# A change to a kernel

A Trainium2 kernel in Tile for eight cores. Each change is traced through the code before it is run; then its result is given, and at the end why.

## The inputs

From the reference program:

~~~python
D_MODEL = 1024
BATCH = 1
SEQ = 512
DEPTH = 1
GRID_W = 64
CTX_LEN = 256
HEAD_DIM = 64
N_HEADS = 16
N_KV_HEADS = 4
GROUP = N_HEADS // N_KV_HEADS
ATTN_W = N_HEADS * HEAD_DIM
KV_W = N_KV_HEADS * HEAD_DIM
WINDOW = 128
ATTN_BLOCK = 128
ATTN_SCALE = HEAD_DIM ** -0.5
ROPE_BASE = 10000.0
ROPE_PAIRS = HEAD_DIM // 4
POOL_WINDOWS = (2, 4, 8, 16)
N_POOL_GROUPS = len(POOL_WINDOWS)
POOL_W = D_MODEL
POOL_GROUP_W = POOL_W // N_POOL_GROUPS
IN_W = ATTN_W + 2 * KV_W + POOL_W + 2 * D_MODEL
SPLIT_POINTS = (ATTN_W, ATTN_W + KV_W, ATTN_W + 2 * KV_W,
                ATTN_W + 2 * KV_W + POOL_W, ATTN_W + 2 * KV_W + POOL_W + D_MODEL)
N_EXPERTS = 32
TOP_K = 4
D_FF = D_MODEL
SWIGLU_ALPHA = 1.702
SWIGLU_LIMIT = 7.0
EXPERT_BLOCK = 128
NORM_EPS = 1e-5
NEG_INF = -1e30
kernel_name = 'hybrid_dit_gqa_pool_moe_block'
_drawn_inputs = setup_float32
def setup_float32(seed: int = 0) -> dict:
    key = jax.random.key(0)
    ks = jax.random.split(key, 24)
    def nrm(k, shape, scale):
        return jax.random.normal(k, shape, jnp.float32) * scale
    D = D_MODEL
    return {
        'x': nrm(ks[0], (BATCH, SEQ, D), 1.0),
        'c': nrm(ks[1], (BATCH, D), 1.0),
        'ctx': nrm(ks[2], (BATCH, CTX_LEN, D), 1.0),
        'c_ctx': nrm(ks[3], (D,), 1.0),
        'w_ada': nrm(ks[4], (DEPTH, D, 6 * D), 0.5 * D ** -0.5),
        'b_ada': nrm(ks[5], (DEPTH, 6 * D), 0.02),
        'norm1_g': 1.0 + nrm(ks[6], (DEPTH, D), 0.02),
        'norm2_g': 1.0 + nrm(ks[7], (DEPTH, D), 0.02),
        'w_in': nrm(ks[8], (DEPTH, D, IN_W), D ** -0.5),
        'b_in': nrm(ks[9], (DEPTH, IN_W), 0.02),
        'attn_sink': nrm(ks[10], (DEPTH, N_HEADS), 0.5),
        'w_pool': nrm(ks[11], (DEPTH, N_POOL_GROUPS, POOL_GROUP_W, POOL_GROUP_W), POOL_GROUP_W ** -0.5),
        'pool_scale': 1.0 + nrm(ks[12], (DEPTH, POOL_W), 0.02),
        'w_attn_br': nrm(ks[13], (DEPTH, ATTN_W, D), ATTN_W ** -0.5),
        'w_pool_br': nrm(ks[14], (DEPTH, POOL_W, D), POOL_W ** -0.5),
        'w_out': nrm(ks[15], (DEPTH, D, D), D ** -0.5),
        'w_router': nrm(ks[16], (DEPTH, D, N_EXPERTS), D ** -0.5),
        'b_router': nrm(ks[17], (DEPTH, N_EXPERTS), 0.01),
        'w_gu': nrm(ks[18], (DEPTH, N_EXPERTS, D, 2 * D_FF), D ** -0.5),
        'b_gu': nrm(ks[19], (DEPTH, N_EXPERTS, 2 * D_FF), 0.02),
        'w_down': nrm(ks[20], (DEPTH, N_EXPERTS, D_FF, D), D_FF ** -0.5),
        'b_down': nrm(ks[21], (DEPTH, N_EXPERTS, D), 0.02),
        'final_g': 1.0 + nrm(ks[22], (D,), 0.02),
    }
def setup_float32(seed=0):
    import zlib
    import numpy as np
    out = dict(_drawn_inputs(seed))
    spreads = {}
    factors = {'ctx': 3.335,
     'norm1_g': 8.0,
     'norm2_g': 19.682,
     'b_in': 6.552,
     'attn_sink': 8.0,
     'pool_scale': 7.963,
     'b_router': 48.84,
     'b_gu': 42.091,
     'b_down': 64.0,
     'final_g': 8.326}
    for name, (base, spread) in spreads.items():
        noise = np.random.default_rng([zlib.crc32(name.encode()), seed]).standard_normal(out[name].shape)
        drawn = base * np.exp(spread * noise) if base else spread * noise
        out[name] = __import__('jax').numpy.asarray(drawn.astype(out[name].dtype))
    for name, factor in factors.items():
        out[name] = (out[name] * factor).astype(out[name].dtype)
    return out
def setup_inputs():
    return {k: jnp.asarray(v).astype(jnp.bfloat16) for k, v in setup_float32(0).items()}
~~~

## The kernel

This version passes the check below. Parts that the changes do not touch are left out, as marked.

~~~python
import numpy as np
import ml_dtypes
import concourse.bass as bass
import concourse.tile as tile
from concourse import mybir
bf = mybir.dt.bfloat16
f32 = mybir.dt.float32
AF = mybir.ActivationFunctionType
ALU = mybir.AluOpType
AX = mybir.AxisListType
CORES8 = ("core_a", "core_b", "hbm")
D = 1024
SEQ = 512
C = 96
NE = 4
SCALE = 64.0 ** -0.5
EPS = 1e-5
WINDOW_NS = 1400
def input_shard_spec():
    return {
        "w_attn_br": (None, None, CORES8),
        "w_pool_br": (None, None, CORES8),
# ... lines 23 to 25 left out
        "attn_sink": (None, CORES8),
        "w_gu": (None, CORES8, None, None),
        "b_gu": (None, CORES8, None),
        "w_down": (None, CORES8, None, None),
        "b_down": (None, CORES8, None),
    }
def _consts():
    n = 128
    i = np.arange(n)
    ident = np.eye(n, dtype=np.float32)
    rot = np.zeros((n, n), np.float32)
    for m in range(n):
        if (m % 32) < 16:
            rot[m + 16, m] = -1.0
        else:
            rot[m - 16, m] = 1.0
    t = np.arange(SEQ)
    row = (t // 64).astype(np.float32)
    col = (t % 64).astype(np.float32)
    inv = 10000.0 ** (-np.arange(16, dtype=np.float32) / 16)
    ang = np.zeros((64, SEQ), np.float32)
    for d in range(64):
        ang[d] = (row if d < 32 else col) * inv[d % 16]
# ... lines 49 to 53 left out
    ustrict = (i[:, None] < i[None, :]).astype(np.float32)
    ones = np.ones((n, n), np.float32)
    iota = np.tile(np.arange(C, dtype=np.float32)[None, :], (n, 1))
    a = np.concatenate([ident, ones, left, right, ustrict, iota], 1)
    f = np.concatenate([rot, cos, sin], 1).astype(np.float32)
    pool = np.zeros((4, n, 5, n), np.float32)
    for g, w in enumerate((2, 4, 8, 16)):
        h = w // 2
        B = np.zeros((SEQ, SEQ), np.float64)
        for tt in range(SEQ):
            lo, hi = max(tt - h, 0), min(tt + h, SEQ)
            B[tt, lo:hi] = 1.0 / (hi - lo)
            B[tt, tt] -= 1.0
        BT = B.T
        blk = lambda s, d_: BT[s * n:(s + 1) * n, d_ * n:(d_ + 1) * n]
        for j, (s, d_) in enumerate([(1, 1), (0, 0), (3, 3), (0, 1), (2, 1)]):
            pool[g, :, j, :] = blk(s, d_)
    c = lambda v: np.ascontiguousarray(v).astype(ml_dtypes.bfloat16)
    return c(a), np.ascontiguousarray(f), c(pool.reshape(4, n, 5 * n))
def kernel(tc, ins, outs):
    nc = tc.nc
    V, S, G, T = nc.vector, nc.scalar, nc.gpsimd, nc.tensor
# ... lines 76 to 80 left out
    GROUPS = [list(range(8))]
    SYNC = mybir.DependencyInfo(mybir.DependencyClass.Sync, mybir.DependencyReason.DATA)
    with (
        tc.tile_pool(name="per", bufs=1) as per,
        tc.tile_pool(name="ring", bufs=6) as ring,
        tc.tile_pool(name="ps", bufs=4, space=bass.MemoryType.PSUM) as ps,
        tc.tile_pool(name="ps2", bufs=2, space=bass.MemoryType.PSUM) as ps2,
    ):
        def bank(shape, dt=f32):
            return ps.tile(shape, dt, tag="b", name="b")
        def rsqrt(o, v, tmp):
            yi = o.bitcast(mybir.dt.int32)
            V.tensor_scalar(yi, v.bitcast(mybir.dt.int32), 1, None, ALU.arith_shift_right)
            V.tensor_scalar(yi, yi, -1.0, 1597463007.0, ALU.mult, ALU.add)
            for _ in range(2):
                V.scalar_tensor_tensor(tmp, o, -0.5, o, ALU.mult, ALU.mult)
                V.tensor_tensor(tmp, tmp, v, ALU.mult)
                V.scalar_tensor_tensor(o, tmp, 1.5, o, ALU.add, ALU.mult)
        def bank2(shape, dt=f32):
            return ps2.tile(shape, dt, tag="b2", name="b2")
        CA = per.tile([128, 128 * 5 + C], bf, name="CA")
        ident, ones, ML, MR, US = (CA[:, i * 128:(i + 1) * 128] for i in range(5))
        IOTA = CA[:, 640:640 + C]
        am_all = per.tile([128, 16, 512], bf, name="am_all")
        attn_all, merged_all = am_all[:, 0:8, :], am_all[:, 8:16, :]
        pool_all = per.tile([128, 8, 512], bf, name="pool_all")
        out_all = am_all[0:64].rearrange("p (r h) f -> p r (h f)", h=2)
        modA = per.tile([128, 8, 2, 2], f32, name="modA")
        modB = per.tile([128, 8, 4], f32, name="modB")
        st_all = per.tile([128, 8, 132], f32, name="st_all")
        x1_all = per.tile([128, 8, 64], f32, name="x1_all")
        cols = per.tile([128, 73], f32, name="cols")
        bgu = per.tile([128, 64], f32, name="bgu")
        bdn = per.tile([128, 1024], bf, name="bdn")
        x1T = per.tile([128, 512], f32, name="x1T")
        PW = per.tile([C, NE, 512], bf, name="PW")
        xg = per.tile([128, NE, 8, C], bf, name="xg")
        modx = per.tile([128, 4, 8], f32, name="modx")
        wq = []
        def chained_load(out, in_, ns):
            d = nc.sync.dma_start(out=out, in_=in_)
            after = 0
            for prev, pns in reversed(wq):
                if after >= WINDOW_NS:
                    tc.add_manual_dep(d.ins, prev.ins.name, SYNC, reason="stream window")
                    break
                after += pns
            wq.append((d, ns))
            return d
        nch = [0]
        late_pool = [None]
        def chunk(shape):
            i = nch[0]
            nch[0] += 1
            pool = ring if i < 6 or 14 <= i < 20 else late_pool[0]
            return pool.tile(shape, bf, tag="w", name="w")
        def load_expert(e):
            wg = ins["w_gu"][0, e].rearrange("(k p) f -> p k f", p=128)
            wd = ins["w_down"][0, e].rearrange("(k p) f -> p k f", p=128)
            parts = []
            for src, n in ((wg, 0), (wg, 2), (wg, 1), (wg, 3), (wd, 0), (wd, 1)):
                w = chunk([128, 8, 512])
                for z in range(4):
                    chained_load(w[:, 2 * z:2 * z + 2, :], src[:, 2 * z:2 * z + 2, n * 512:(n + 1) * 512], 795)
                parts.append(w)
            return parts
        cc_cm = tc.collective(
            replica_groups=GROUPS,
# ... lines 149 to 151 left out
        with cc_cm as cc:
            sm = cc.sems
            with tc.tile_pool(name="b2p", bufs=1) as b2:
                br_cm = tc.tile_pool(name="brp", bufs=1)
                br = br_cm.__enter__()
                ar_cm = tc.tile_pool(name="early", bufs=1, side="right")
                er = ar_cm.__enter__()
                cx = er.tile([128, 2, 8], bf, name="cx")
                nc.sync.dma_start(out=cx[:, 0, :], in_=ins["c"][0].rearrange("(p k) -> p k", k=8))
                nc.scalar.dma_start(out=cx[:, 1, :], in_=ins["c_ctx"][:].rearrange("(p k) -> p k", k=8))
                wadA = er.tile([128, 8, 256], bf, name="wadA", tag="wadA")
                wada = ins["w_ada"][0].rearrange("(p k) c -> p k c", k=8)
                chained_load(wadA[:], wada[:, :, bass.ds(pid * 256, 256)], 1556)
                rowA = er.tile([56, 128], bf, name="rowA")
                nc.scalar.dma_start(out=rowA[0:8, :], in_=ins["norm1_g"][0].rearrange("(a b) -> a b", b=128))
                nc.scalar.dma_start(out=rowA[8:56, :], in_=ins["b_ada"][0].rearrange("(a b) -> a b", b=128))
                nc.scalar.dma_start(out=CA[:], in_=ca_d[:, :])
                CF = er.tile([128, 1152], f32, name="CF")
                ROT, COS, SIN = CF[:, 0:128], CF[:, 128:640], CF[:, 640:1152]
                xin = er.tile([128, 6, 1024], bf, name="xin", tag="x12")
                rows = er.tile([17, 128], bf, name="rows")
                brow = er.tile([33, 576], bf, name="brow")
                G.memset(brow[:], 0.0)
                brr = er.tile([1, 34], bf, name="brr")
                shr = er.tile([128, 8, 33], bf, name="shr")
                G.memset(shr[:], 0.0)
                G.memset(bdn[:], 0.0)
                V1 = er.tile([128, 6, 65], bf, name="V1")
                V.memset(V1[:, :, 64:65], 1.0)
                KT = er.tile([65, 768], bf, name="KT")
                V.memset(KT[64:65, :], 1.0)
                stdr = er.tile([33, 768], bf, name="stdr")
                V.memset(stdr[:], 0.0)
                onef = br.tile([128, 1], bf, name="onef")
                V.memset(onef[:], 1.0)
                kcol = (pid // 2) * 64 + 1024
                vcol = (pid // 2) * 64 + 1280
                bin_ = ins["b_in"]
                win = er.tile([128, 8, 832], bf, name="win")
                wi = ins["w_in"][0].rearrange("(k p) c -> p k c", p=128)
                ldx = lambda t: chained_load(xin[:, t, :], ins["x"][0, t * 128:(t + 1) * 128, :] if t < 4 else ins["ctx"][0, (t - 4) * 128:(t - 3) * 128, :], 795)
                tiny = lambda o, i_: nc.sync.dma_start(out=o, in_=i_)
                for t in range(4):
                    ldx(t)
# ... lines 196 to 204 left out
                ldx(4)
                tiny(brr[:, 0:2], ins["attn_sink"][0:1, :])
                ldx(5)
                tiny(brow[0:1, 320:448], bin_[0:1, bass.ds(pid * 128 + 3584, 128)])
                chained_load(win[:, :, 256:320], wi[:, :, bass.ds(vcol, 64)], 728)
                tiny(brow[0:1, 448:576], bin_[0:1, bass.ds(pid * 128 + 2560, 128)])
                chained_load(win[:, :, 320:576], wi[:, :, bass.ds((pid // 2) * 256 + 1536, 256)], 1589)
                tiny(brr[:, 2:34], ins["b_router"][0:1, :])
                chained_load(win[:, :, 576:704], wi[:, :, bass.ds(pid * 128 + 3584, 128)], 1456)
                tiny(rows[0:8, :], ins["norm2_g"][0].rearrange("(a b) -> a b", b=128))
                chained_load(win[:, :, 704:832], wi[:, :, bass.ds(pid * 128 + 2560, 128)], 1456)
                tiny(rows[8:16, :], ins["final_g"][:].rearrange("(a b) -> a b", b=128))
                tiny(rows[16:17, :], ins["pool_scale"][0:1, :])
                poolB = er.tile([128, 5, 128], bf, name="poolB")
                chained_load(poolB[:].rearrange("p a b -> p (a b)"), cp_d[bass.ds(pid // 2, 1), :, :].rearrange("g p f -> (g p) f"), 496)
                wpool = er.tile([128, 2, 128], bf, name="wpool")
                chained_load(wpool[:], ins["w_pool"][0, 0].rearrange("(a p) d -> p a d", p=128), 364)
                wadB = ring.tile([128, 8, 512], bf, tag="w", name="wadB")
                chained_load(wadB[:], wada[:, :, bass.ds(pid * 512 + 2048, 512)], 3144)
                wab = br.tile([128, 8, 128], bf, name="wab")
                wpb = br.tile([128, 8, 128], bf, name="wpb")
                wout = br.tile([128, 8, 128], bf, name="wout")
                wr = br.tile([128, 8, 32], bf, name="wr")
                for t_, nm in ((wpb, "w_pool_br"), (wab, "w_attn_br"), (wout, "w_out")):
                    chained_load(t_[:], ins[nm][0].rearrange("(k p) c -> p k c", p=128), 1456)
                chained_load(wr[:], ins["w_router"][0].rearrange("(k p) e -> p k e", p=128), 448)
                gurow = er.tile([64, 128], bf, name="gurow")
                tiny(gurow[:], ins["b_gu"][0].rearrange("e (j p) -> (e j) p", p=128))
                tiny(bdn[0:4, :], ins["b_down"][0])
                Wt = [load_expert(0)]
                ET = mybir.EngineType
                ms_cm = tc.manual_schedule(engines={ET.PE, ET.Activation, ET.DVE})
                ms_cm.__enter__()
                wz = br.tile([128, 512], bf, name="wz")
                V.memset(wz[:], 0.0)
                def warm(n):
                    p = bank([128, 512])
                    for _ in range(n):
                        T.matmul(p[:], wz[:, 0:128], wz[:], start=True, stop=True)
                warm(8)
                th = er.tile([128, 16], f32, name="th")
                cflat = cx[:].rearrange("p v k -> p (v k)")
                S.activation(th[:], cflat, AF.Tanh, scale=0.5)
                V.tensor_scalar(th[:], th[:], 0.5, 0.5, ALU.mult, ALU.add)
                scf = er.tile([128, 2, 8], f32, name="scf")
                V.tensor_tensor(scf[:].rearrange("p v k -> p (v k)"), th[:], cflat, ALU.mult)
                sc = er.tile([128, 2, 2, 8], bf, name="sc")
                V.tensor_copy(sc[:, 0], scf[:])
                V.tensor_tensor(sc[:, 1], scf[:], sc[:, 0], ALU.subtract)
                pr = bank([128, 56], bf)
                T.transpose(pr[:], rowA[:], ident[0:56, 0:56])
                V.tensor_copy(cols[:, 0:56], pr[:])
                pa = bank([128, 2, 4])
# ... lines 258 to 260 left out
                mA0 = er.tile([128, 2, 2], f32, name="mA0")
                V.tensor_copy(mA0[:], pa[:, :, 0:2])
                mA = er.tile([128, 2, 2], f32, name="mA")
                V.tensor_tensor(mA[:], mA0[:], pa[:, :, 2:4], ALU.add)
                inc = cc.remote_dma_broadcast_einops(modA[:], mA[:], remote_sem=sm[0], repeat="R p a b -> S p R a b")
                ssq = er.tile([128, 6], f32, name="ssq")
                rs1 = er.tile([128, 6], f32, name="rs1")
                rtmp = er.tile([128, 6], f32, name="rtmp")
                std = er.tile([128, 6], bf, name="std")
                rsh = er.tile([128, 2, 6], bf, name="rsh")
                xT = er.tile([128, 8, 768], bf, name="xT")
                jk = er.tile([128, 1024], bf, name="jk", tag="t1")
                rsB = er.tile([128, 768], f32, name="rsB")
                cosr = er.tile([128, 512], f32, name="cosr")
                sinr = er.tile([128, 512], f32, name="sinr")
                gs1 = er.tile([128, 2, 8], f32, name="gs1")
                wc = er.tile([128, 8, 128], bf, name="wc")
                ws = er.tile([128, 8, 320], bf, name="ws", tag="wadA")
                bro = er.tile([33, 576], bf, name="bro")
                def xtrans(t):
                    p = bank([128, 8, 128], bf)
                    for k in range(8):
                        T.transpose(p[:, k, :], xin[:, t, k * 128:(k + 1) * 128], ident)
                    return p
                def xsq(t):
                    S.activation(jk[:], xin[:, t, :], AF.Square, accum_out=ssq[:, t:t + 1])
                def stats_ops(a, b):
                    o, v, tmp = rs1[:, a:b], ssq[:, a:b], rtmp[:, a:b]
                    oi, vi = o.bitcast(mybir.dt.int32), v.bitcast(mybir.dt.int32)
                    ops = [lambda: V.tensor_scalar(v, v, 1.0 / D, EPS, ALU.mult, ALU.add),
                           lambda: V.tensor_scalar(oi, vi, 1, None, ALU.arith_shift_right),
                           lambda: V.tensor_scalar(oi, oi, -1.0, 1597463007.0, ALU.mult, ALU.add)]
                    for _ in range(2):
                        ops += [lambda: V.scalar_tensor_tensor(tmp, o, -0.5, o, ALU.mult, ALU.mult),
                                lambda: V.tensor_tensor(tmp, tmp, v, ALU.mult),
                                lambda: V.scalar_tensor_tensor(o, tmp, 1.5, o, ALU.add, ALU.mult)]
                    ops += [lambda: V.tensor_copy(rsh[:, 0, a:b], o),
                            lambda: V.tensor_tensor(std[:, a:b], v, o, ALU.mult),
                            lambda: V.tensor_tensor(rsh[:, 1, a:b], o, rsh[:, 0, a:b], ALU.subtract)]
                    return ops
                def weave(*lists):
                    lists = [list(l) for l in lists]
                    while any(lists):
                        for l in lists:
                            if l:
                                l.pop(0)()
# ... lines 307 to 336 left out
                V.tensor_copy(b5[:, 4:6, 1, :], b5[:, 6:8, 0, :])
                def scale(lo, hi):
                    return [lambda k=k: V.tensor_scalar(ws[:, k, lo:hi], win[:, k, lo:hi], gs1[:, 0, k:k + 1], None, ALU.mult) for k in range(8)]
                def proj(w, c0, n, lo, hi):
                    p = bank([n, hi - lo])
                    for k in range(8):
                        T.matmul(p[:], w[:, k, c0:c0 + n], xT[:, k, lo:hi], start=(k == 0), stop=False)
                    return p
                def proj_bias(p, b0, n, lo, hi):
                    T.matmul(p[:], bro[:, b0:b0 + n], stdr[:, lo:hi], start=False, stop=True)
                n4 = lambda ap: ap.rearrange("p (n q) -> p n q", n=4)
                Q2 = er.tile([65, 4, 2, 128], bf, name="Q2")
# ... lines 349 to 371 left out
                raw = er.tile([128, 512], f32, tag="raw", name="raw")
                S.copy(raw[:], pq[:])
                t1 = er.tile([128, 512], f32, tag="t1", name="t1")
                t2 = er.tile([128, 512], f32, tag="t2", name="t2")
# ... lines 376 to 390 left out
                t1 = er.tile([128, 512], f32, tag="t1", name="t1")
                t2 = er.tile([128, 512], f32, tag="t2", name="t2")
# ... lines 393 to 404 left out
                nsink = er.tile([128, 2], f32, name="nsink")
                psink = er.tile([128, 2], f32, name="psink")
                brb = br.tile([128, 32], f32, name="brb")
# ... lines 408 to 410 left out
                un = er.tile([128, 4, 256], bf, name="un")
                def vcproj():
                    p = bank([128, 2, 64])
                    for t in (4, 5):
                        for k in range(8):
                            T.matmul(p[:, t - 4, :], xT[:, k, t * 128:(t + 1) * 128], wc[:, k, 64:128], start=(k == 0), stop=False)
                        T.matmul(p[:, t - 4, :], stdr[:, t * 128:(t + 1) * 128], bro[:, 256:320], start=False, stop=True)
                    V.tensor_tensor(V1[:, 4:6, 0:64], p[:], rs1[:, 4:6].unsqueeze(2).to_broadcast([128, 2, 64]), ALU.mult)
                def vuproj(t):
                    p = bank([128, 320])
                    T.matmul(p[:], xT[:, 0, t * 128:(t + 1) * 128], win[:, 0, 256:576], start=True, stop=False)
                    T.matmul(p[:, 0:64], stdr[:, t * 128:(t + 1) * 128], bro[:, 256:320], start=False, stop=False)
                    for k in range(1, 8):
                        T.matmul(p[:], xT[:, k, t * 128:(t + 1) * 128], win[:, k, 256:576], start=False, stop=(k == 7))
                    V.tensor_scalar(V1[:, t, 0:64], p[:, 0:64], rs1[:, t:t + 1], None, ALU.mult)
                    S.activation(un[:, t, :], p[:, 64:320], AF.Copy, scale=rs1[:, t:t + 1])
                attn = er.tile([128, 512], bf, name="attn")
                att = {}
                def band(n):
                    return max(n - 1, 0), min(n + 1, 3) + 1
                def pass1(n):
                    lo, hi = band(n)
                    nl = hi - lo
                    H = nl * 64 + 128
                    mx = er.tile([128, 2], f32, tag="mx", name="mx", bufs=2)
# ... lines 436 to 451 left out
                    nm = er.tile([128, 2], bf, tag="nm", name="nm", bufs=2)
                    V.scalar_tensor_tensor(nm[:], mx[:], -1.0, nsink[:], ALU.mult, ALU.min)
                    att[n] = nm
                def pass1b(n):
                    nm = att[n]
                    pn = bank([65, 2, 128])
                    for a in range(2):
                        T.matmul(pn[:, a, :], nm[:, a:a + 1].to_broadcast([128, 65]), ident, start=True, stop=True)
                    V.tensor_copy(Q2[64:65, n, :, :], pn[64:65])
                    es = er.tile([128, 2], f32, tag="es", name="es", bufs=2)
                    V.tensor_tensor(es[:], nm[:], psink[:], ALU.add)
                    S.activation(es[:], es[:], AF.Exp, scale=SCALE)
                    att[n] = es
                def pass2(n):
                    lo, hi = band(n)
                    kts = [4, 5] + list(range(lo, hi))
                    PT = er.tile([128, 5, 2, 128], bf, tag="PT", name="PT", bufs=2)
# ... lines 469 to 481 left out
                def pv(n):
                    es, PT, kts = att[n]
                    po = bank([128, 2, 65])
                    for a in range(2):
                        for i, kt in enumerate(kts):
                            T.matmul(po[:, a, :], PT[:, i, a, :], V1[:, kt, :], start=(i == 0), stop=(i == len(kts) - 1))
                    V.tensor_tensor(es[:], es[:], po[:, :, 64], ALU.add)
                    V.reciprocal(es[:], es[:])
                    an = er.tile([128, 2, 64], bf, tag="an", name="an", bufs=2)
                    V.tensor_tensor(an[:], po[:, :, 0:64], es[:].unsqueeze(2).to_broadcast([128, 2, 64]), ALU.mult)
                    att[n] = an
                def fin(n):
                    p = bank([128, 128], bf)
                    T.transpose(p[:], att[n][:].rearrange("p a d -> p (a d)"), ident)
                    V.tensor_copy(attn[:, n * 128:(n + 1) * 128], p[:])
                def send_attn(h):
                    return cc.remote_dma_broadcast_einops(attn_all[:, :, h * 256:(h + 1) * 256], attn[:, h * 256:(h + 1) * 256], remote_sem=sm[2 if h == 0 else 9], repeat="R p f -> S p R f")
# ... lines 499 to 532 left out
                pr2 = bank([128, 17], bf)
                T.transpose(pr2[:], rows[:], ident[0:17, 0:17])
                V.tensor_copy(cols[:, 56:73], pr2[:])
                diff = er.tile([128, 2, 512], bf, name="diff")
                for ct in range(2):
                    p = bank([128, 512])
                    for t in range(4):
                        o = p[:, t * 128:(t + 1) * 128]
                        lst = [(t, 1 if t == 0 else 2 if t == 3 else 0)]
                        if t > 0:
                            lst.append((t - 1, 3))
                        if t < 3:
                            lst.append((t + 1, 4))
                        for i, (src, bi) in enumerate(lst):
                            T.matmul(o, un[:, src, ct * 128:(ct + 1) * 128], poolB[:, bi, :], start=(i == 0), stop=(i == len(lst) - 1), skip_group_check=True)
                    S.copy(diff[:, ct, :], p[:])
                pm = bank([128, 512])
                for ct in range(2):
                    T.matmul(pm[:], wpool[:, ct, :], diff[:, ct, :], start=(ct == 0), stop=(ct == 1))
                pl = er.tile([128, 512], bf, name="pl")
# ... lines 553 to 555 left out
                for g, c0 in ((0, 704), (1, 576)):
                    p = proj(win, c0, 128, 0, 512)
                    proj_bias(p, c0 - 256, 128, 0, 512)
                    t_ = br.tile([128, 512], f32, name=f"sg{g}")
                    V.tensor_tensor(t_[:], p[:], rsB[:, 0:512], ALU.mult)
                    S.activation(t_[:], t_[:], AF.Tanh, scale=0.5)
                    sg.append(t_)
                xsT = br.tile([128, 512], bf, name="xsT")
                V.tensor_copy(xsT[:], xT[:, bass.ds(pid, 1), 0:512].rearrange("p a b -> p (a b)"))
# ... lines 565 to 570 left out
                mB = br.tile([128, 4], f32, name="mB")
                mB0 = br.tile([128, 4], f32, name="mB0")
# ... lines 573 to 575 left out
                pg = bank([128, 64], bf)
                T.transpose(pg[:], gurow[:], ident[0:64, 0:64])
                V.tensor_copy(bgu[:], pg[:])
                ar_cm.__exit__(None, None, None)
                late_cm = tc.tile_pool(name="late", bufs=8, side="right", reuse_waits="tile")
                late_pool[0] = late_cm.__enter__()
                Wt.append(load_expert(1))
                def warmb(n):
                    p = bank2([128, 512])
                    for _ in range(n):
                        T.matmul(p[:], wz[:, 0:128], wz[:], start=True, stop=True)
                mg = br.tile([128, 512], bf, name="mg")
                im = []
# ... lines 589 to 597 left out
                for h in range(2):
# ... lines 599 to 603 left out
                    V.tensor_tensor(mg[:, hs], sg[0][:, hs], sg[1][:, hs], ALU.add)
                    im.append(cc.remote_dma_broadcast_einops(merged_all[:, :, hs], mg[:, hs], remote_sem=sm[3 if h == 0 else 10], repeat="R p f -> S p R f"))
                cc.wait_inc(sm[8], ib, acquire=[modB[:]])
                V.tensor_tensor(modx[:].rearrange("p a b -> p (a b)"), modB[:].rearrange("p r j -> p (r j)"), cols[:, 24:56], ALU.add)
                my = br.tile([128, 8], f32, name="my")
                V.tensor_copy(my[:, 0:3], modx[:, 0:3, bass.ds(pid, 1)].rearrange("p a b -> p (a b)"))
                V.tensor_copy(my[:, 3:4], cols[:, 56:64][:, bass.ds(pid, 1)])
                V.tensor_scalar(my[:, 4:5], my[:, 2:3], 1.0, my[:, 3:4], ALU.add, ALU.mult)
                wrs = br.tile([128, 32], bf, name="wrs")
                V.tensor_copy(wrs[:], wr[:, bass.ds(pid, 1), :].rearrange("p a b -> p (a b)"))
                shb = br.tile([128, 8, 128], bf, name="shb")
                V.tensor_copy(shb[:], modx[:, 1, :].unsqueeze(2).to_broadcast([128, 8, 128]))
                pc0 = bank([128, 32])
                for k in range(8):
                    T.matmul(pc0[:], shb[:, k, :], wr[:, k, :], start=(k == 0), stop=(k == 7))
                c0 = br.tile([128, 32], f32, name="c0")
                V.tensor_tensor(c0[:], pc0[:], brb[:], ALU.add)
                warmb(7)
                sq = br.tile([128, 512], bf, name="sq")
                yh = br.tile([128, 2, 512], bf, name="yh")
                py = bank([128, 4, 128], bf)
                yn = br.tile([128, 512], bf, name="yn")
                st = br.tile([128, 2, 66], f32, name="st")
                ist = []
                for h in range(2):
# ... lines 629 to 633 left out
                    V.scalar_tensor_tensor(x1T[:, hs], po_[:], my[:, 0:1], xsT[:, hs], ALU.mult, ALU.add)
                    S.activation(yh[:, 0, hs], x1T[:, hs], AF.Copy, scale=my[:, 4:5])
                    S.activation(sq[:, hs], x1T[:, hs], AF.Square)
                    V.scalar_tensor_tensor(yh[:, 1, hs], x1T[:, hs], my[:, 4:5], yh[:, 0, hs], ALU.mult, ALU.subtract)
                    pst = bank([128, 2, 33])
                    for t in range(2):
                        ts_ = slice(h * 256 + t * 128, h * 256 + t * 128 + 128)
                        T.transpose(py[:, 2 * h + t, :], yh[:, 0, ts_], ident)
                        T.matmul(pst[:, t, 32:33], sq[:, ts_], onef[:], start=True, stop=True, skip_group_check=True)
                        for j in range(2):
                            T.matmul(pst[:, t, 0:32], yh[:, j, ts_], wrs[:], start=(j == 0), stop=(j == 1), skip_group_check=True)
                    V.tensor_copy(st[:, h, :], pst[:].rearrange("p a b -> p (a b)"))
                    ist.append(cc.remote_dma_broadcast_einops(st_all[:, :, h * 66:(h + 1) * 66], st[:, h, :], remote_sem=sm[4 if h == 0 else 11], repeat="R p f -> S p R f"))
                    S.copy(yn[:, hs], py[:, 2 * h:2 * h + 2, :].rearrange("p a b -> p (a b)"))
                    if h == 0:
                        warmb(2)
# ... lines 650 to 652 left out
                tot = br.tile([128, 4, 32], f32, name="tot")
                rs2 = br.tile([128, 4], f32, name="rs2")
                vr2 = br.tile([128, 2, 4], f32, name="vr2")
                sv = st_all[:].rearrange("p r (t f) -> p t f r", t=4)
                for h in range(2):
                    t2_ = slice(2 * h, 2 * h + 2)
                    cc.wait_inc(sm[4 if h == 0 else 11], ist[h], acquire=[st_all[:, :, h * 66:(h + 1) * 66]])
                    V.tensor_reduce(vr2[:, 0, t2_], sv[:, t2_, 32, :], AX.X, ALU.add)
                    if h == 0:
                        V.tensor_reduce(tot[:, t2_, :], sv[:, t2_, 0:32, :], AX.X, ALU.add)
                V.tensor_scalar(vr2[:, 0], vr2[:, 0], 1.0 / D, EPS, ALU.mult, ALU.add)
                V.tensor_reduce(tot[:, 2:4, :], sv[:, 2:4, 0:32, :], AX.X, ALU.add)
                rsqrt(rs2[:], vr2[:, 0], vr2[:, 1])
                L = br.tile([128, 4, 32], f32, name="L")
                for t in range(4):
                    V.scalar_tensor_tensor(L[:, t, :], tot[:, t, :], rs2[:, t:t + 1], c0[:], ALU.mult, ALU.add)
                Lm = b2.tile([128, 4, 4], f32, name="Lm")
                V.tensor_copy(Lm[:], L[:, :, bass.ds(pid * 4, 4)])
                m8 = b2.tile([128, 4, 8], f32, name="m8")
                for t in range(4):
                    V.max(m8[:, t, :], L[:, t, :])
                mk = b2.tile([128, 4, 4], bf, name="mk")
                V.tensor_tensor(mk[:], Lm[:], m8[:, :, 3:4].to_broadcast([128, 4, 4]), ALU.is_ge)
                rk = b2.tile([128, 4, 4], f32, name="rk")
                V.tensor_tensor(rk[:], mk[:], rs2[:].unsqueeze(2).to_broadcast([128, 4, 4]), ALU.mult)
                ppos = bank([128, 4, 4])
                for t in range(4):
                    for t0 in range(t):
                        T.matmul(ppos[:, t, :], ones, mk[:, t0, :], start=(t0 == 0), stop=False, skip_group_check=True)
                    T.matmul(ppos[:, t, :], US, mk[:, t, :], start=(t == 0), stop=True, skip_group_check=True)
                pos = b2.tile([128, 4, 4], f32, name="pos")
                V.tensor_copy(pos[:], ppos[:])
                warmb(2)
                oh = b2.tile([128, NE, 4, C], bf, name="oh")
                ow = b2.tile([128, NE, 4, C], bf, name="ow")
                h2 = attn_all.rearrange("p r (t d) -> p r t d", t=4)
                def onehot(e):
                    for t in range(4):
                        V.tensor_scalar(oh[:, e, t, :], IOTA, pos[:, t, e:e + 1], rk[:, t, e:e + 1], ALU.is_equal, ALU.mult)
                def gather(e):
                    for hf in range(2):
                        p = bank([128, 4, C])
                        for k in range(4):
                            for t in range(4):
                                T.matmul(p[:, k, :], h2[:, hf * 4 + k, t, :], oh[:, e, t, :], start=(t == 0), stop=(t == 3))
                        V.tensor_tensor(xg[:, e, hf * 4:hf * 4 + 4, :], p[:], modx[:, 1, hf * 4:hf * 4 + 4].unsqueeze(2).to_broadcast([128, 4, C]), ALU.add)
                onehot(0)
                onehot(1)
                cc.wait_inc(sm[5], iyn, acquire=[attn_all])
                gather(0)
                gather(1)
                ms_cm.__exit__(None, None, None)
                e4 = b2.tile([128, 4, 4], f32, name="e4")
                V.tensor_tensor(e4[:], m8[:, :, 0:4], m8[:, :, 0:1].to_broadcast([128, 4, 4]), ALU.subtract)
                S.activation(e4[:], e4[:], AF.Exp)
                den = b2.tile([128, 4], f32, name="den")
                V.tensor_reduce(den[:], e4[:], AX.X, ALU.add)
                V.reciprocal(den[:], den[:])
                ge = b2.tile([128, 4, 4], f32, name="ge")
                V.tensor_tensor(ge[:], Lm[:], m8[:, :, 0:1].to_broadcast([128, 4, 4]), ALU.subtract)
                S.activation(ge[:], ge[:], AF.Exp)
                V.tensor_tensor(ge[:], ge[:], mk[:], ALU.mult)
                V.tensor_tensor(ge[:], ge[:], den[:].unsqueeze(2).to_broadcast([128, 4, 4]), ALU.mult)
                def pw(e):
                    for t in range(4):
                        G.tensor_scalar(ow[:, e, t, :], IOTA, pos[:, t, e:e + 1], ge[:, t, e:e + 1], ALU.is_equal, ALU.mult)
                    p = bank([C, 512], bf)
                    for t in range(4):
                        T.transpose(p[:, t * 128:(t + 1) * 128], ow[:, e, t, :], ident)
                    S.copy(PW[:, e, :], p[:])
                br_cm.__exit__(None, None, None)
                with tc.tile_pool(name="work", bufs=2, reuse_waits="tile") as work:
                    y = work.tile([C, NE, 1024], bf, name="y", tag="y", bufs=1)
                    for e in range(2, NE):
                        Wt.append(load_expert(e))
                    sel = work.tile([128, NE, C], bf, tag="sel", name="sel", bufs=1)
                    V.tensor_scalar(sel[:], ident[:, 0:NE].unsqueeze(2).to_broadcast([128, NE, C]), 2.0, None, ALU.mult)
                    yc = work.tile([128, 8, 512], bf, tag="yc", name="yc", bufs=1)
                    def up(e):
                        wt = Wt[e]
                        act = work.tile([128, 8, C], bf, tag="act", name="act")
                        xe = xg[:, e]
                        for hf in range(2):
                            pgl = []
                            for part in range(2):
                                p = bank([128, 4, C])
                                w = wt[2 * hf + part]
                                for j in range(4):
                                    for k in range(8):
                                        T.matmul(p[:, j, :], w[:, k, j * 128:(j + 1) * 128], xe[:, k, :], start=(k == 0), stop=(k == 7))
                                pgl.append(p)
                            bg = bgu[:, e * 16 + hf * 4: e * 16 + hf * 4 + 4].unsqueeze(2).to_broadcast([128, 4, C])
                            bl = bgu[:, e * 16 + 8 + hf * 4: e * 16 + 8 + hf * 4 + 4].unsqueeze(2).to_broadcast([128, 4, C])
                            g_ = work.tile([128, 4, C], bf, tag="g_", name="g_")
                            l_ = work.tile([128, 4, C], bf, tag="l_", name="l_")
                            t_ = work.tile([128, 4, C], bf, tag="t_", name="t_")
                            V.tensor_tensor(g_[:], pgl[0][:], bg, ALU.add)
                            V.tensor_scalar(g_[:], g_[:], 7.0, None, ALU.min)
                            S.activation(t_[:], g_[:], AF.Tanh, scale=0.851)
                            V.tensor_tensor(l_[:], pgl[1][:], bl, ALU.add)
                            V.tensor_scalar(l_[:], l_[:], 7.0, -7.0, ALU.min, ALU.max)
                            V.scalar_tensor_tensor(t_[:], t_[:], 1.0, g_[:], ALU.add, ALU.mult)
                            V.scalar_tensor_tensor(act[:, hf * 4:hf * 4 + 4, :], l_[:], 1.0, t_[:], ALU.add, ALU.mult)
                        return act
                    def down(e, act):
                        py2 = bank2([C, 2, 512])
                        for h in range(2):
                            T.matmul(py2[:, h, :], sel[:, e, :], bdn[:, h * 512:(h + 1) * 512], start=True, stop=False)
                            for f in range(8):
                                T.matmul(py2[:, h, :], act[:, f, :], Wt[e][4 + h][:, f, :], start=False, stop=(f == 7))
                            S.activation(y[:, e, h * 512:(h + 1) * 512], py2[:, h, :], AF.Copy, scale=0.5)
                    ms2 = tc.manual_schedule(engines={ET.PE})
                    ms2.__enter__()
                    a0 = up(0)
                    onehot(2)
                    gather(2)
                    down(0, a0)
                    a1 = up(1)
                    onehot(3)
                    gather(3)
                    down(1, a1)
                    a2 = up(2)
                    for e in range(NE):
                        pw(e)
                    down(2, a2)
                    a3 = up(3)
                    for k in range(8):
                        p = bank([128, 512])
                        for e2 in range(3):
                            T.matmul(p[:], y[:, e2, k * 128:(k + 1) * 128], PW[:, e2, :], start=(e2 == 0), stop=(e2 == 2))
                        S.activation(yc[:, k, :], p[:], AF.Copy, scale=modx[:, 3, k:k + 1])
                    down(3, a3)
                    ms2.__exit__(None, None, None)
                    iy = 0
                    pav = pool_all[:].rearrange("p r (k t) -> p r k t", k=8)
                    for k in range(8):
                        p = bank([128, 512])
                        T.matmul(p[:], y[:, 3, k * 128:(k + 1) * 128], PW[:, 3, :], start=True, stop=True)
                        V.scalar_tensor_tensor(yc[:, k, :], p[:], modx[:, 3, k:k + 1], yc[:, k, :], ALU.mult, ALU.add)
                        if k % 4 == 3:
                            ks = slice(k - 3, k + 1)
                            iy += cc.remote_dma_broadcast_einops(pav[:, :, ks, :], yc[:, ks, :], remote_sem=sm[6], rearrange="R p k (S t) -> S p R k t")
                    cc.wait_inc(sm[6], ix + iy, acquire=[x1_all[:], pool_all[:]])
                    pf = bank([128, 512])
                    for r in range(8):
                        T.matmul(pf[:], ident, pool_all[:, r, :], start=(r == 0), stop=(r == 7))
                    x2 = work.tile([128, 8, 64], f32, tag="x2", name="x2", bufs=1)
                    V.tensor_tensor(x2[:], pf[:].rearrange("p (k t) -> p k t", k=8), x1_all[:], ALU.add)
                    sq2 = work.tile([128, 8, 64], bf, tag="sq2", name="sq2", bufs=1)
                    S.activation(sq2[:], x2[:], AF.Square)
                    pss = bank([128, 64])
                    for k in range(8):
                        T.matmul(pss[:], ones, sq2[:, k, :], start=(k == 0), stop=(k == 7))
                    r3 = work.tile([128, 64], f32, tag="r3", name="r3", bufs=1)
                    vr3 = work.tile([128, 2, 64], f32, tag="vr3", name="vr3", bufs=1)
                    V.tensor_scalar(vr3[:, 0], pss[:], 1.0 / D, EPS, ALU.mult, ALU.add)
                    rsqrt(r3[:], vr3[:, 0], vr3[:, 1])
                    xf = work.tile([128, 8, 64], f32, tag="xf", name="xf", bufs=1)
                    V.tensor_tensor(xf[:], x2[:], cols[:, 64:72].unsqueeze(2).to_broadcast([128, 8, 64]), ALU.mult)
                    xo = work.tile([128, 8, 64], bf, tag="xo", name="xo", bufs=1)
                    V.tensor_tensor(xo[:], xf[:], r3[:].unsqueeze(1).to_broadcast([128, 8, 64]), ALU.mult)
                    pz = bank([64, 1024], bf)
                    for k in range(8):
                        T.transpose(pz[:, k * 128:(k + 1) * 128], xo[:, k, :], ident)
                    zo = work.tile([64, 1024], bf, tag="zo", name="zo", bufs=1)
                    S.copy(zo[:, 0:512], pz[:, 0:512])
                    V.tensor_copy(zo[:, 512:1024], pz[:, 512:1024])
                    inc = cc.remote_dma_broadcast_einops(out_all, zo[:], remote_sem=sm[7], repeat="R p f -> S p R f")
                    cc.wait_inc(sm[7], inc, acquire=[out_all])
                late_cm.__exit__(None, None, None)
        nc.sync.dma_start(out=outs[0][0].rearrange("(r p) f -> p r f", p=64), in_=out_all)
~~~

## The check

Each version is built for the chip and then run in the instruction-level simulator with its race detector on. The run must end, and the outputs must be finite and agree with the reference within bounds. A version can fail by a data race, a semaphore race, a deadlock, NaN or inf, wrong values, a read of memory that it has not written, or a refusal by the build. The simulator fills memory that was never written with NaN and refuses most reads of bytes that still belong to an earlier tile. Tile gives a tile its slot at its first write; tiles of one tag take their slots in the order in which the code first writes them, while other ready work may be reordered; a deadlock over slots is found when the kernel is built. The race detector takes semaphore waits and drains, with what follows from them, as order. Queue order serves between TensorE's matmuls and transposes, except in the row-tile case below; on another engine it does not order a compute instruction's write after an earlier compute instruction's read, whatever the distance. It also counts as data races, when nothing orders them, two engines on one PSUM bank and 32-partition quadrant, reads included; two matmuls from different row tiles of one tiling mode into one bank and quadrant; and two Pool instructions in which different Q7 cores both read or both write the same 16 partitions, the cores being counted from each operand's start partition. A wait on an engine's compute instruction covers its earlier compute instructions. Most reads of SBUF or PSUM bytes last written under another tensor's name are refused, padding included.

## Change 1, to the kernel above

~~~diff
--- before.py
+++ after.py
@@ -121,7 +121,7 @@
             d = nc.sync.dma_start(out=out, in_=in_)
             after = 0
             for prev, pns in reversed(wq):
-                if after >= WINDOW_NS:
+                if after >= (WINDOW_NS):
                     tc.add_manual_dep(d.ins, prev.ins.name, SYNC, reason="stream window")
                     break
                 after += pns
@@ -690,14 +690,25 @@
                     for t in range(4):
                         V.tensor_scalar(oh[:, e, t, :], IOTA, pos[:, t, e:e + 1], rk[:, t, e:e + 1], ALU.is_equal, ALU.mult)
                 def gather(e):
+                    gather_to(xg[:, e], oh[:, e])
+                def gather_to(dst, o_):
                     for hf in range(2):
                         p = bank([128, 4, C])
                         for k in range(4):
                             for t in range(4):
-                                T.matmul(p[:, k, :], h2[:, hf * 4 + k, t, :], oh[:, e, t, :], start=(t == 0), stop=(t == 3))
-                        V.tensor_tensor(xg[:, e, hf * 4:hf * 4 + 4, :], p[:], modx[:, 1, hf * 4:hf * 4 + 4].unsqueeze(2).to_broadcast([128, 4, C]), ALU.add)
+                                T.matmul(p[:, k, :], h2[:, hf * 4 + k, t, :], o_[:, t, :], start=(t == 0), stop=(t == 3))
+                        V.tensor_tensor(dst[:, hf * 4:hf * 4 + 4, :], p[:], modx[:, 1, hf * 4:hf * 4 + 4].unsqueeze(2).to_broadcast([128, 4, C]), ALU.add)
                 onehot(0)
                 onehot(1)
+                pcnt = bank([128, 4])
+                for t in range(4):
+                    T.matmul(pcnt[:], ones, mk[:, t, :], start=(t == 0), stop=(t == 3))
+                cmax = b2.tile([128, 1], f32, name="cmax")
+                V.tensor_reduce(cmax[:], pcnt[:], AX.X, ALU.max)
+                cint = b2.tile([128, 1], mybir.dt.int32, name="cint")
+                V.tensor_copy(cint[:], cmax[:])
+                pj = b2.tile([128, 4, 4], f32, name="pj")
+                V.tensor_copy(pj[:], pos[:])
                 cc.wait_inc(sm[5], iyn, acquire=[attn_all])
                 gather(0)
                 gather(1)
@@ -729,9 +740,9 @@
                     V.tensor_scalar(sel[:], ident[:, 0:NE].unsqueeze(2).to_broadcast([128, NE, C]), 2.0, None, ALU.mult)
                     yc = work.tile([128, 8, 512], bf, tag="yc", name="yc", bufs=1)
                     def up(e):
-                        wt = Wt[e]
+                        return up_with(e, Wt[e], xg[:, e])
+                    def up_with(e, wt, xe):
                         act = work.tile([128, 8, C], bf, tag="act", name="act")
-                        xe = xg[:, e]
                         for hf in range(2):
                             pgl = []
                             for part in range(2):
@@ -754,13 +765,54 @@
                             V.scalar_tensor_tensor(t_[:], t_[:], 1.0, g_[:], ALU.add, ALU.mult)
                             V.scalar_tensor_tensor(act[:, hf * 4:hf * 4 + 4, :], l_[:], 1.0, t_[:], ALU.add, ALU.mult)
                         return act
+                    def overflow():
+                        n_tok = nc.values_load(cint[0:1, 0:1], min_val=0, max_val=SEQ)
+                        with tc.If(n_tok > C):
+                            with tc.For_i(1, (SEQ + C - 1) // C, 1):
+                                V.tensor_scalar(pj[:], pj[:], -float(C), None, ALU.add)
+                                for e in range(NE):
+                                    overflow_expert(e)
+                    def overflow_expert(e):
+                        wg = ins["w_gu"][0, e].rearrange("(k p) f -> p k f", p=128)
+                        wd = ins["w_down"][0, e].rearrange("(k p) f -> p k f", p=128)
+                        scr = ring.tile([128, 8, 512], bf, tag="w", name="w")[:].rearrange("p k f -> p (k f)")
+                        xo_ = scr[:, 0:8 * C].rearrange("p (k c) -> p k c", k=8)
+                        oo = scr[:, 768:768 + 4 * C].rearrange("p (t c) -> p t c", t=4)
+                        wo = scr[:, 1152:1152 + 4 * C].rearrange("p (t c) -> p t c", t=4)
+                        PWo = scr[0:C, 1536:2048]
+                        yo = scr[0:C, 2048:3072]
+                        wt = []
+                        for src, n in ((wg, 0), (wg, 2), (wg, 1), (wg, 3)):
+                            w = ring.tile([128, 8, 512], bf, tag="w", name="w")
+                            nc.sync.dma_start(out=w[:], in_=src[:, :, n * 512:(n + 1) * 512])
+                            wt.append(w)
+                        for t in range(4):
+                            V.tensor_scalar(oo[:, t, :], IOTA, pj[:, t, e:e + 1], rk[:, t, e:e + 1], ALU.is_equal, ALU.mult)
+                            V.tensor_scalar(wo[:, t, :], IOTA, pj[:, t, e:e + 1], ge[:, t, e:e + 1], ALU.is_equal, ALU.mult)
+                        gather_to(xo_, oo)
+                        pt = bank([C, 512], bf)
+                        for t in range(4):
+                            T.transpose(pt[:, t * 128:(t + 1) * 128], wo[:, t, :], ident)
+                        S.copy(PWo, pt[:])
+                        act = up_with(e, wt, xo_)
+                        for n in range(2):
+                            w = ring.tile([128, 8, 512], bf, tag="w", name="w")
+                            nc.sync.dma_start(out=w[:], in_=wd[:, :, n * 512:(n + 1) * 512])
+                            wt.append(w)
+                        down_with(e, act, wt, lambda h: yo[:, h * 512:(h + 1) * 512])
+                        for k in range(8):
+                            p = bank([128, 512])
+                            T.matmul(p[:], yo[:, k * 128:(k + 1) * 128], PWo, start=True, stop=True)
+                            V.scalar_tensor_tensor(yc[:, k, :], p[:], modx[:, 3, k:k + 1], yc[:, k, :], ALU.mult, ALU.add)
                     def down(e, act):
+                        down_with(e, act, Wt[e], lambda h: y[:, e, h * 512:(h + 1) * 512])
+                    def down_with(e, act, wt, dst):
                         py2 = bank2([C, 2, 512])
                         for h in range(2):
                             T.matmul(py2[:, h, :], sel[:, e, :], bdn[:, h * 512:(h + 1) * 512], start=True, stop=False)
                             for f in range(8):
-                                T.matmul(py2[:, h, :], act[:, f, :], Wt[e][4 + h][:, f, :], start=False, stop=(f == 7))
-                            S.activation(y[:, e, h * 512:(h + 1) * 512], py2[:, h, :], AF.Copy, scale=0.5)
+                                T.matmul(py2[:, h, :], act[:, f, :], wt[4 + h][:, f, :], start=False, stop=(f == 7))
+                            S.activation(dst(h), py2[:, h, :], AF.Copy, scale=0.5)
                     ms2 = tc.manual_schedule(engines={ET.PE})
                     ms2.__enter__()
                     a0 = up(0)
@@ -782,6 +834,7 @@
                             T.matmul(p[:], y[:, e2, k * 128:(k + 1) * 128], PW[:, e2, :], start=(e2 == 0), stop=(e2 == 2))
                         S.activation(yc[:, k, :], p[:], AF.Copy, scale=modx[:, 3, k:k + 1])
                     down(3, a3)
+                    overflow()
                     ms2.__exit__(None, None, None)
                     iy = 0
                     pav = pool_all[:].rearrange("p r (k t) -> p r k t", k=8)
~~~

### Trace

1. Hunks in order.
 - `chained_load`: parentheses around `WINDOW_NS`.
 - `gather` becomes a wrapper over `gather_to(dst, o_)`. Added after `onehot(1)`: `pcnt` (PSUM tag "b") and `cmax`, `cint`, `pj` (pool `b2`).
 - `up` wraps `up_with(e, wt, xe)`.
 - New `overflow` and `overflow_expert`: ring tag "w", PSUM tags "b" and "b2", work tags "act", "g_", "l_", "t_", and `yc`. `down` wraps `down_with`.
 - `overflow()` is called after `down(3, a3)`, inside `ms2`.

2. Parentheses. `after >= (WINDOW_NS)` is the same comparison. The chained dependencies are unchanged.

3. `gather` wrapper. For e=2, hf=1, k=3: rhs was `oh[:, 2, t, :]` and is now `oh[:, 2][:, t, :]`; destination was `xg[:, 2, 4:8, :]` and is now `xg[:, 2][:, 4:8, :]`. Same bytes. `up` passes `Wt[e]` and `xg[:, e]`, and `down` writes `y[:, e, h*512:...]` through the lambda, called at h=0 and h=1. `Wt[3]` exists before `down` runs. Values match.

4. `pcnt`. Stationary `ones` [128,128] and moving `mk[:, t, :]` [128,4] are both bf16, with four matmuls t=0..3, `start` on the first and `stop` on the last. The output is 4 fp32 columns in one bank, each row holding the count of expert e. `mk` is written by the `is_ge` line before. Does the extra "b" tile block a slot? Four slots exist; `ppos` has been drained by `pos`, and `pcnt` is drained by `V.tensor_reduce(cmax[:], pcnt[:], AX.X, ALU.max)`, which is traced before `gather(0)`. Its one PSUM input is legal for VectorE, and the fp32 result goes to SBUF. The slot is freed before four further banks are needed.

5. `cint` is int32 converted from a whole number of at most 512, exact in fp32. `values_load(..., min_val=0, max_val=SEQ)` reads `cint[0:1, 0:1]`, written whole. Bounds hold. `pj` is a full copy of `pos`.

6. Space. `cmax`, `cint`, `pj` add 32+32+64 = 128 bytes per partition to `b2`. In the late phase: `per` 47,616, ring 6 x 8,192 = 49,152, late 8 x 8,192 = 65,536, `b2` about 6,784, `work` about 33,792; sum 202,880 against about 208 KiB. That leaves about 10 KB. In the early phase `er` and `br` sit beside `b2`, and `br` is about 22 KB. The visible `er` tiles come to about 87 KB, which is within about 1 KB of the room left. Some `er` tiles may be in left-out lines, so that total cannot be formed. Growth is 128 bytes; this stays a small open risk.

7. Ring slots in `overflow_expert`. Before the call the ring holds chunks 14..19: `Wt[2]` parts 2..5 and `Wt[3]` parts 0,1. Their readers are `up(2)`, `down(2)` and `up(3)`, all before `overflow()`. First writes per expert: wt0..wt3 by DMA, then scr by `oo`, then wd0, then wd1. That is seven tiles on six slots. Does wd1 wait for ever? It needs the slot of wt0, whose last reader is in `up_with`, traced before the `for n in range(2)` loads. `scr` is called first but first written fifth, after wt3. For expert 1, wt0 takes expert 0's wt1 slot, already read, and scr's slot comes free after the eight final matmuls of expert 0. No tile waits on a later one.

8. `scr` layout of 4096 columns: `xo_` 0..767, `oo` 768..1151, `wo` 1152..1535, `PWo` 1536..2047, `yo` 2048..3071. They are disjoint. `gather_to` fills all 8 k of `xo_` before `up_with` reads. `PWo` and `yo` are written on partitions 0..95, the same ones read by `T.matmul(p[:], yo[:, ...], PWo, ...)`. Nothing unwritten is read, and all names are the one tile.

9. PSUM in `overflow_expert`. `gather_to` takes banks one at a time, `pt` is [96,512] bf16 in one bank (1 KiB), `up_with` holds two at once, and `down_with` uses one "b2" tile of two banks. The peak is within four plus two slots. `act` has two buffers, and `a3` ends in `down(3)`.

10. Loop arithmetic. `(512+95)//96` = 6, so trips are 1..5. Trip 1: `pj = pos - 96`, matching positions 96..191. Trip 3: 288..383. Trip 5: 480..575, which covers 511. Unselected tokens have `rk` and `ge` of 0 through `mk`, so a matching position contributes nothing. Empty slots are multiplied by zero in `PWo`. Each pass adds into `yc` with `modx[:, 3, k]`, and the final expert-3 term adds later. The sums are correct whether or not the branch is taken.

11. Loop-carried hazards. `pj` is rewritten in place on VectorE after reads in the previous trip. The default back edge is a drain and an all-engine barrier, so reads finish first. The same covers ring slots reused by DMA in the next trip.

12. Later remote writes. `out_all` aliases `attn_all`, which the new gathers read through `h2`. Can another core's final broadcast land meanwhile? A peer sends `zo` only after its `cc.wait_inc(sm[6], ix + iy, ...)`, which needs this core's `yc` sends. Those sends follow the VectorE writes of `yc`, which follow the overflow's `yc` updates, which consume the gathers. A core that takes the branch holds its peers back. The order closes.

13. Divergence between cores. Counts differ per core, but the branch contains no collective, broadcast or remote wait. Peers simply wait at `sm[6]`. No count is lost, because the sends stay outside the `If`.

14. Control flow inside `ms2` and the collective. The block is one scheduled unit, and its operands `ge`, `rk`, `pj`, `modx`, `sel`, `bdn`, `yc` are written before it. `ge` is computed outside any manual order, but its dependency is tracked. Whether the builder objects to a dynamic block here cannot be settled from the printed lines.

15. Weighing. No certain fault appears. The riskiest new access is the `h2` read in the overflow gathers beside peers' writes to `out_all`, closed by `cc.wait_inc(sm[6], ix + iy, ...)` on those peers. Second is the seventh ring tile, closed by `up_with` preceding the down-weight loads. What remains is a build refusal over control flow or the 128 bytes. The forecast is a pass.

Verdict before the run: it passes the check (chance of passing: 72 in 100).

### Result

The version passed the check.

## Why change 1 passed

A near version deadlocked:

~~~text
concourse.bass_interp.DeadlockException: Deadlock detected!
Tile act_2286 (needed by I-2213, BassTileConditionalBlock from kernel.py::770) is waiting for a slot of tag 'act' (without tag= or offset=, a tile's tag is its name) of pool 'work' (bufs=2); only 1 of that tag's slots is held (by act_2006), but this control-flow block can't start until as many are free as its body uses.
If the tiles on a line above must be live at the same time, raise bufs= for their tag or give some of them another tag.
Core 0, ins I-3272, InstMatmult from kernel.py::812 deadlocked waiting for instruction I-2213, BassTileConditionalBlock from kernel.py::770 to start in instruction I-3272
[cut]
~~~

From that version to this one:

~~~diff
--- before.py
+++ after.py
@@ -834,6 +834,6 @@
                             T.matmul(p[:], y[:, e2, k * 128:(k + 1) * 128], PW[:, e2, :], start=(e2 == 0), stop=(e2 == 2))
                         S.activation(yc[:, k, :], p[:], AF.Copy, scale=modx[:, 3, k:k + 1])
+                    down(3, a3)
                     overflow()
-                    down(3, a3)
                     ms2.__exit__(None, None, None)
                     iy = 0
~~~

The place most likely to break is the entry of the `tc.If` block. The near version's message gives the rule: the block "can't start until as many are free as its body uses". The body reaches `up_with`, which allocates `act = work.tile([128, 8, C], bf, tag="act", name="act")` once for each of four experts. The tag has `bufs=2`, so both slots must be free at entry.

In the near version `overflow()` stood before `down(3, a3)`, and `a3` still held one `act` slot (likely `act_2006`). Its last readers are the matmuls of `down(3, a3)`. Under `manual_schedule(engines={ET.PE})` these stay behind the block on TensorE, while the block waited for the slot they would free. The message shows both halves: `act_2286` lacks a slot, and an `InstMatmult` waits for the `BassTileConditionalBlock` to start.

Here `down(3, a3)` precedes `overflow()`, so its reads of `act[:, f, :]` release `a3` first. The same rule reaches ring tag "w", where the body can use all six slots. Chunks 14 to 19 have their last reads in `up(2)`, `down(2)` and `up(3)`, all traced earlier, so those slots are free too.

On a chip. No chip run of this version is shown, and a pass in the simulator leaves that open.

The trace in hindsight. The outcome was right, and step 9 decided it: "`act` has two buffers, and `a3` ends in `down(3)`" quotes the right release. It did not state the entry rule, that both slots must be free before the block starts. Step 7 tested ring reuse by order inside the body, which does not test that rule, though its list of last readers satisfies it. Step 15 ranked the `h2` reads and the seventh ring tile as riskiest and left the `act` slots out.

Recounted, the chunk numbers, the five trips, the 202,880 bytes and the 128 bytes of growth hold. 

The result settles the doubts of steps 6 and 14: the early tiles fit, and the builder accepts the dynamic block there. Step 6 rested partly on left-out lines. Whether a run entered the overflow branch is not shown.

To carry over. When a runtime `If` block that allocates pool tiles is added under a manual engine order, check for each tag that its body allocates from that tiles live at its entry and not used in the body have their last reader before the block, or that `bufs=` leaves slots to spare, so that as many slots are free as the body uses.
